# A change to a kernel

A Trainium2 kernel in raw Bass. Each change is traced through the code before it is run; then its result is given, and at the end why.

## The inputs

From the reference program:

~~~python
D_MODEL = 2048
BATCH = 1
SEQ = 256
DEPTH = 1
N_MIXERS = 2
GM_WIDTH = D_MODEL
GM_GROUPS = 8
GM_GROUP_DIM = GM_WIDTH // GM_GROUPS
GM_CHUNK = 128
NSA_HEAD_DIM = 128
NSA_HEADS = D_MODEL // NSA_HEAD_DIM
NSA_KV_HEADS = 4
NSA_GQA = NSA_HEADS // NSA_KV_HEADS
CMP_LEN = 32
CMP_STRIDE = 16
SEL_BLK = 64
SEL_TOPN = 16
SEL_LOCAL = 2
WINDOW = 512
Q_BLK = 128
FORCE = 1.0e4
NSA_Q_DIM = NSA_HEADS * NSA_HEAD_DIM
NSA_KV_DIM = NSA_KV_HEADS * NSA_HEAD_DIM
NSA_IN_DIM = NSA_Q_DIM + 6 * NSA_KV_DIM + 3 * NSA_HEADS
N_GROUPS = 4
EXP_PER_GROUP = 8
N_EXPERTS = N_GROUPS * EXP_PER_GROUP
TOP_K = 2
D_EXPERT = 512
MOE_BLK = 256
EPS = 1e-6
NEG = -1e30
kernel_name = "hybrid_gmlp_nsa_hmoe"
_drawn_inputs = setup_inputs
def setup_inputs(seed: int = 0) -> dict:
    key = jax.random.key(seed)
    keys = list(jax.random.split(key, 32))
    def nrm(shape, scale):
        return jax.random.normal(keys.pop(), shape, jnp.float32) * scale
    n_a = (DEPTH + N_MIXERS - 1) // N_MIXERS
    n_b = DEPTH // N_MIXERS
    Dh = NSA_HEAD_DIM
    return {
        "x": nrm((BATCH, SEQ, D_MODEL), 1.0),
        "norm_mix": 1.0 + nrm((DEPTH, D_MODEL), 0.02),
        "norm_ffn": 1.0 + nrm((DEPTH, D_MODEL), 0.02),
        "norm_final": 1.0 + nrm((D_MODEL,), 0.02),
        "a_w_in": nrm((n_a, D_MODEL, 2 * GM_WIDTH), D_MODEL ** -0.5),
        "a_ln_g": 1.0 + nrm((n_a, GM_WIDTH), 0.02),
        "a_ln_b": nrm((n_a, GM_WIDTH), 0.02),
        "a_w_s": nrm((n_a, GM_GROUPS, GM_CHUNK, GM_CHUNK), GM_CHUNK ** -0.5),
        "a_b_s": 1.0 + nrm((n_a, GM_GROUPS, GM_CHUNK), 0.02),
        "a_w_out": nrm((n_a, GM_WIDTH, D_MODEL), GM_WIDTH ** -0.5),
        "b_w_in": nrm((n_b, D_MODEL, NSA_IN_DIM), D_MODEL ** -0.5),
        "b_ck_pe": nrm((n_b, CMP_LEN, Dh), 0.1),
        "b_ck_w1": nrm((n_b, CMP_LEN * Dh, Dh), (CMP_LEN * Dh) ** -0.5),
        "b_ck_w2": nrm((n_b, Dh, Dh), Dh ** -0.5),
        "b_cv_pe": nrm((n_b, CMP_LEN, Dh), 0.1),
        "b_cv_w1": nrm((n_b, CMP_LEN * Dh, Dh), (CMP_LEN * Dh) ** -0.5),
        "b_cv_w2": nrm((n_b, Dh, Dh), Dh ** -0.5),
        "b_w_out": nrm((n_b, NSA_Q_DIM, D_MODEL), NSA_Q_DIM ** -0.5),
        "r_w_group": nrm((DEPTH, D_MODEL, N_GROUPS), D_MODEL ** -0.5),
        "r_b_group": nrm((DEPTH, N_GROUPS), 0.01),
        "r_w_exp": nrm((DEPTH, D_MODEL, N_EXPERTS), D_MODEL ** -0.5),
        "r_b_exp": nrm((DEPTH, N_EXPERTS), 0.01),
        "e_w_gate": nrm((DEPTH, N_EXPERTS, D_MODEL, D_EXPERT), D_MODEL ** -0.5),
        "e_w_up": nrm((DEPTH, N_EXPERTS, D_MODEL, D_EXPERT), D_MODEL ** -0.5),
        "e_w_down": nrm((DEPTH, N_EXPERTS, D_EXPERT, D_MODEL), D_EXPERT ** -0.5),
    }
def setup_inputs(seed=0):
    import zlib
    import numpy as np
    out = dict(_drawn_inputs(seed))
    spreads = {}
    factors = {'norm_final': 7.455,
     'a_ln_g': 20.812,
     'a_ln_b': 18.211,
     'a_b_s': 10.853,
     'r_b_group': 20.909,
     'r_b_exp': 16.46,
     'norm_ffn': 6.285}
    for name, (base, spread) in spreads.items():
        noise = np.random.default_rng([zlib.crc32(name.encode()), seed]).standard_normal(out[name].shape)
        drawn = base * np.exp(spread * noise) if base else spread * noise
        out[name] = jnp.asarray(drawn.astype(out[name].dtype))
    for name, factor in factors.items():
        out[name] = (out[name] * factor).astype(out[name].dtype)
    return out
~~~

## The kernel

This version passes the check below. Parts that the changes do not touch are left out, as marked.

~~~python
from contextlib import ExitStack
import concourse.bass as bass
from concourse import mybir
F32 = mybir.dt.float32
F32R = mybir.dt.float32r
I32 = mybir.dt.int32
BF16 = mybir.dt.bfloat16
ALU = mybir.AluOpType
ACT = mybir.ActivationFunctionType
AX_X = mybir.AxisListType.X
P = 128
EPS = 1e-6
CAP = 32
BIG = 1.0e30
def hybrid_layer(nc, x, norm_mix, norm_ffn, norm_final, w_in, ln_g, ln_b, w_s, b_s, w_out,
                 r_w_group, r_b_group, r_w_exp, r_b_exp, e_gate, e_up, e_down, out):
    _, T, D = x.shape
    NT = T // P
    KD = D // P
    NBLK = 512
    NB = D // NBLK
    GRP = w_s.shape[1]
    GD = D // GRP
    NGRP = r_w_group.shape[2]
    NEXP = r_w_exp.shape[2]
    EPG = NEXP // NGRP
    NR = NGRP + NEXP
    FE = e_gate.shape[3]
    FT = FE // P
    NC = 12
    KC = 4
    HC = 8
    NQ = P // CAP
    MAXP = T // CAP
    assert (NT, KD, NB, FT, NQ, GD, NGRP * EPG) == (2, 16, 4, 4, 4, 256, NEXP)
    with ExitStack() as ctx:
        def sem(name):
            return ctx.enter_context(nc.semaphore(name))
        def sb(name, shape, dt=F32, stack=ctx):
            return stack.enter_context(nc.sbuf_tensor(name, shape, dt))
        ring = sb("ring", [P, NC, 2048])
        h = sb("h", [P, NT, D])
        v = sb("v", [P, NT, D])
        ident = sb("ident", [P, P])
        iota_cap = sb("iota_cap", [P, CAP])
        before = sb("before", [P, P], BF16)
        ones_bf = sb("ones_bf", [P, P], BF16)
        ones = sb("ones", [P, P])
        w_router = sb("w_router", [P, KD, NR])
# ... lines 50 to 67 left out
        rstd_x, rms_x, ssq_x, rstd_v, std_v = (rows[:, i, :] for i in range(5))
        rstd_h, rms_h, ssq_h, rstd_o, rms_o, ssq_o = (rows[:, i, :] for i in range(5, 11))
        with ExitStack() as mixer:
            xT_hi = sb("xT_hi", [P, KD, T], F32R, mixer)
            xT_lo = sb("xT_lo", [P, KD, T], F32R, mixer)
            w_raw = sb("w_raw", [P, 4, 2, NBLK], F32, mixer)
            w_hi = sb("w_hi", [P, 2, 2, NBLK], F32R, mixer)
            w_lo = sb("w_lo", [P, 2, 2, NBLK], F32R, mixer)
            u = sb("u", [P, 2, NT, NBLK], F32, mixer)
        acc = sb("acc", [P, NT, D])
        g_final = sb("g_final", [P, D])
        xe = sb("xe", [P, NBLK])
        xeT = sb("xeT", [P, KC, NQ, CAP])
        gu = sb("gu", [P, 256])
        silu_g = sb("silu_g", [P, 2, 2 * CAP])
        hT = sb("hT", [P, 2, 2 * CAP])
        y = sb("y", [P, D])
        scatT = sb("scatT", [P, NT, P])
        y_x = sb("y_x", [CAP, D])
        scatT_x = sb("scatT_x", [CAP, NT, P])
        scat = sb("scat", [P, NT, P])
        scat_x = sb("scat_x", [P, NT, CAP])
        sel = sb("sel", [P, NT, CAP])
        iota_pass = sb("iota_pass", [P, CAP])
        lg = sb("lg", [P, NT, NR])
        rt = sb("rt", [P, 12, NT, NEXP])
        rc = sb("rc", [P, 8, NT])
        rx = sb("rx", [P, 4, NEXP])
        ws_raw = ring[:, 9, 0:GRP * P].rearrange("p (g s) -> p g s", g=GRP)
        ws_T = ring[:, 9, GRP * P:2 * GRP * P].rearrange("p (g s) -> p g s", g=GRP)
        g_ln, b_ln = ring[:, 10, :], ring[:, 11, :]
        h_T = v[:, :, :].rearrange("p a (b t) -> p (a b) t", t=T)
        bank = [ctx.enter_context(nc.psum_tensor(f"bank{i}", [P, NBLK], F32)) for i in range(8)]
        Z = [[bank[0], bank[1]], [bank[2], bank[3]]]
        X = bank[4:8]
        L = bank[6:8]
        R = bank[4]
        COUNTS = slice(128, 128 + NEXP)
        O = bank[0:4]
        XE, GU, TR, Y = bank[4], bank[5], bank[6], bank[7]
        x_in = [sem(f"x_in{q}") for q in range(NB)]
        raw_in = [sem(f"raw_in{s}") for s in range(4)]
        chunk_in = [sem(f"chunk_in{c}") for c in range(NC)]
        cols_in, cols_ps, cols_done = sem("cols_in"), sem("cols_ps"), sem("cols_done")
        ws_in, router_in, ln_in, final_in = sem("ws_in"), sem("router_in"), sem("ln_in"), sem("final_in")
        consts, ws_masked = sem("consts"), sem("ws_masked")
        xt_ps, xt_hi, xt_lo = sem("xt_ps"), sem("xt_hi"), sem("xt_lo")
        hi_done, lo_done, w_used = sem("hi_done"), sem("lo_done"), sem("w_used")
        v_ready, u_ready, y_done = sem("v_ready"), sem("u_ready"), sem("y_done")
        ln_step, ln_done, var_done, std_done = sem("ln_step"), sem("ln_done"), sem("var_done"), sem("std_done")
        wst_ps, wst_done = sem("wst_ps"), sem("wst_done")
        sv_ps, sv_done = sem("sv_ps"), sem("sv_done")
        yt_ps, yt_hi, yt_lo = sem("yt_ps"), sem("yt_hi"), sem("yt_lo")
        sumsq_x_done, rms_x_done, rstd_x_done = sem("sumsq_x_done"), sem("rms_x_done"), sem("rstd_x_done")
        h_done, sumsq_h_done = sem("h_done"), sem("sumsq_h_done")
        ht_ps, ht_act, ht_dve = sem("ht_ps"), sem("ht_act"), sem("ht_dve")
        router_w_ready, count_f_ready = sem("router_w_ready"), sem("count_f_ready")
        ssq_h_done, rms_h_done = sem("ssq_h_done"), sem("rms_h_done")
# ... lines 126 to 131 left out
        chunk_used, no_more_passes = sem("chunk_used"), sem("no_more_passes")
        out_ready_act, acc_g_done = sem("out_ready_act"), sem("acc_g_done")
        ssq_o_done, ssq_o_sum, rms_o_done, rstd_o_done, out_ready, out_stored = (
            sem("ssq_o_done"), sem("ssq_o_sum"), sem("rms_o_done"), sem("rstd_o_done"), sem("out_ready"), sem("out_stored"))
        class PassSems:
            def __init__(self, s):
# ... lines 138 to 152 left out
                self.o_free = sem(f"o_free{s}")
        first, extra = PassSems(""), PassSems("_x")
        def adds_done(n_scatters):
            return n_scatters * NT * NB + NB
        def w_in_half(col, hc):
            return w_in[0, hc * 2 * P:(hc + 1) * 2 * P, bass.ds(col, NBLK)].rearrange("(j p) n -> p j n", p=P)
        def w_out_half(col, hc):
            return w_out[0, hc * 2 * P:(hc + 1) * 2 * P, col:col + NBLK].rearrange("(j p) n -> p j n", p=P)
        def expert_chunk(e, c):
            if c < 8:
                w, k = (e_gate, e_up)[c % 2], c // 2
                return w[0, e, k * KC * P:(k + 1) * KC * P, :].rearrange("(j p) n -> p j n", p=P)
            return e_down[0, e, (c - 8) * P:(c - 7) * P, :]
        def ring_slot(c):
            return ring[:, c, :].rearrange("p (j n) -> p j n", j=KC) if c < 8 else ring[:, c, :]
        def experts(eng, run_pass, scatter, after_extra, at_start=None, before_extra=None):
            with eng.Fori(0, NEXP // NQ) as g:
                for q in range(NQ):
                    e = NQ * g + q
                    count = eng.value_load(count_i[0:1, bass.ds(e, 1)], min_val=0, max_val=T)
                    if at_start is not None:
                        with eng.If(count <= CAP):
                            at_start()
                        with eng.Else():
                            eng.nop()
                    run_pass(first, e, q, e, g)
                    with eng.If(count > CAP):
                        eng.wait_ge(extra_ready, 1)
                        eng.wait_ge(first.y, e + 1)
                        eng.wait_ge(first.o_free, NT * NB * g + NB)
                        n_extra = eng.value_load(extra_i[0:1, bass.ds(e, 1)], min_val=1, max_val=MAXP - 1)
                        n_before = eng.value_load(extra_before_i[0:1, bass.ds(e, 1)], min_val=0,
                                                  max_val=T * 2 // CAP)
                        if before_extra is not None:
                            before_extra()
                        with eng.Fori(0, n_extra) as i:
                            run_pass(extra, n_before + i, 0, e, None)
                            scatter(extra, n_before + i)
                        eng.wait_ge(extra.o_free, adds_done(n_before + n_extra))
                        after_extra()
                    with eng.Else():
                        eng.nop()
                scatter(first, g)
        block = ctx.enter_context(nc.Block())
        @block.sync
        def _(sp):
            def load_half(src, n, hc, fresh=False):
                if not fresh:
                    sp.wait_ge(lo_done, HC * n + hc - 3)
                sp.dma_start(w_raw[:, hc % 4, :, :], src).then_inc(raw_in[hc % 4], 16)
            def load_first_expert(c):
                sp.dma_start(ring_slot(c), expert_chunk(0, c)).then_inc(chunk_in[c], 16)
            for q in range(NB):
                cols = slice(q * NBLK, (q + 1) * NBLK)
                sp.dma_start(h[:, :, cols], x[0, :, cols].rearrange("(t p) d -> p t d", p=P)).then_inc(x_in[q], 16)
                load_half(w_in_half(D, q), 0, q, fresh=True)
            for n in range(2 * NB):
                col = D + n * NBLK if n < NB else (n - NB) * NBLK
                for hc in range(4 if n == 0 else 0, HC):
                    load_half(w_in_half(col, hc), n, hc)
                load_first_expert(n)
            for n in range(NB):
                for hc in range(HC):
                    load_half(w_out_half(n * NBLK, hc), 2 * NB + n, hc)
                c = 2 * NB + n
                if c == 9:
                    sp.wait_ge(sv_ps, NT * GRP // 2)
                if c == 10:
                    sp.wait_ge(ln_done, NT * NB)
                load_first_expert(c)
            sp.wait_ge(w_used, 3 * NB * HC)
            sp.dma_start(g_final[:, :], norm_final.rearrange("(a d) -> a d", a=1).partition_broadcast(P)
                         ).then_inc(final_in, 16)
            with sp.Fori(1, NEXP) as e:
                for c in range(NC):
                    if c == 0:
                        sp.wait_ge(no_more_passes, e)
                    if c in (6, 7):
                        sp.wait_ge(first.gu_ps, e)
                    elif c == NC - 1:
                        sp.wait_ge(first.y_ps, e)
                    else:
                        sp.wait_ge(chunk_used, (NC - 3) * (e - 1) + (c // 2 * 2 + 2 if c < 6 else c - 1))
                    sp.dma_start(ring_slot(c), expert_chunk(e, c)).then_inc(chunk_in[c], 16)
            for t in range(NT):
                for j in range(2):
                    sp.wait_ge((out_ready, out_ready_act)[j], t + 1)
                    cols = slice(j * D // 2, (j + 1) * D // 2)
                    sp.dma_start(out[0, t * P:(t + 1) * P, cols], acc[:, t, cols]).then_inc(out_stored, 16)
            sp.wait_ge(out_stored, 16 * NT * 2)
        @block.gpsimd
        def _(pool):
            pool.memset(ones[:, :], 1.0).then_inc(p_step, 1)
# ... lines 246 to 249 left out
            pool.dma_start(ws_raw, w_s[0].rearrange("g t s -> t g s")).then_inc(ws_in, 16)
            pool.dma_start(w_router[:, :, 0:NGRP], r_w_group[0].rearrange("(k p) n -> p k n", p=P)).then_inc(router_in, 16)
            pool.dma_start(w_router[:, :, NGRP:NR], r_w_exp[0].rearrange("(k p) n -> p k n", p=P)).then_inc(router_in, 16)
            pool.dma_start(b_router[:, 0:NGRP], r_b_group.partition_broadcast(P)).then_inc(router_in, 16)
            pool.dma_start(b_router[:, NGRP:NR], r_b_exp.partition_broadcast(P)).then_inc(router_in, 16)
            pool.dma_start(g_ln, ln_g.partition_broadcast(P)).then_inc(ln_in, 16)
            pool.dma_start(b_ln, ln_b.partition_broadcast(P)).then_inc(ln_in, 16)
            pool.affine_select(out=before[:, :], in_=ones[:, :], compare_op=ALU.is_gt, fill=0.0, base=0,
                               pattern=[[1, P]], channel_multiplier=-1).then_inc(consts, 1)
            pool.memset(ones_bf[:, :], 1.0).then_inc(consts, 1)
            pool.iota(iota_cap[:, :], pattern=[[1, CAP]], base=0, channel_multiplier=0,
                      allow_small_or_imprecise_dtypes=True).then_inc(consts, 1)
            pool.iota(iota_e[:, :, :], pattern=[[0, NT], [1, NEXP]], base=0, channel_multiplier=0,
                      allow_small_or_imprecise_dtypes=True).then_inc(consts, 1)
            pool.wait_ge(router_in, 16 * 4)
            pool.wait_ge(cols_done, 1)
# ... lines 266 to 268 left out
            pool.affine_select(out=ws_raw, in_=ws_raw, compare_op=ALU.is_ge, fill=0.0, base=0,
                               pattern=[[0, GRP], [-1, P]], channel_multiplier=1).then_inc(ws_masked, 1)
            pool.wait_ge(w_used, 3 * NB * HC)
            pool.wait_ge(h_done, NB * NT)
            for t in range(NT):
                pool.tensor_copy(acc[:, t, :], h[:, t, :]).then_inc(acc_init, 1)
            steps = [1]
            def then_step(ins):
                ins.then_inc(p_step, 1)
                steps[0] += 1
                pool.wait_ge(p_step, steps[0])
# ... lines 280 to 295 left out
        IDENT_READY, ALL_CONSTS = 2, 6
        @block.scalar
        def _(act):
            act.dma_start(col_rows[0:KD, :], norm_mix.rearrange("a (k p) -> (a k) p", p=P)).then_inc(cols_in, 16)
            act.dma_start(col_rows[KD:2 * KD, :], norm_ffn.rearrange("a (k p) -> (a k) p", p=P)).then_inc(cols_in, 16)
            act.dma_start(col_rows[2 * KD:2 * KD + GRP, :], b_s[0]).then_inc(cols_in, 16)
            act.wait_ge(cols_ps, 1)
            act.copy(cols_T[:, :], Z[0][0][:, 0:2 * KD + GRP]).then_inc(cols_done, 1)
            act.wait_ge(cols_done, 1)
            def hi_half(n, hc, fresh=False):
                if not fresh:
                    act.wait_ge(w_used, HC * n + hc - 1)
                act.wait_ge(raw_in[hc % 4], 16 * (2 * n + hc // 4 + 1))
                act.copy(w_hi[:, hc % 2, :, :], w_raw[:, hc % 4, :, :]).then_inc(hi_done, 1)
            def gelu_block(n, parity, dst, done):
                act.wait_ge(w_used, HC * (n + 1))
                for t in range(NT):
                    act.activation(dst(t), Z[parity][t][:, :], ACT.Gelu_apprx_tanh,
                                   scale=rstd_x[:, t:t + 1]).then_inc(done, 1)
            def square_x(t):
                act.activation(v[:, t, :], h[:, t, :], ACT.Square, accum_out=ssq_x[:, t:t + 1]).then_inc(sumsq_x_done, 1)
            for hc in range(HC):
                for k in (2 * hc, 2 * hc + 1):
# ... lines 319 to 355 left out
            def bias_v(i):
                g, t = i // NT * 2, i % NT
                act.wait_ge(sv_ps, i + 1)
                for j in range(2):
                    r = act.activation(v[:, t, (g + j) * GD:(g + j + 1) * GD], X[i % 4][:, j * GD:(j + 1) * GD],
                                       ACT.Identity, bias=bias_s[:, g + j:g + j + 1])
                r.then_inc(sv_done, 1)
# ... lines 363 to 372 left out
            def yT_hi(i):
                act.wait_ge(w_used, HC * (2 * NB - 1) + i + 1)
                act.wait_ge(yt_ps, i + 1)
                act.copy(xT_hi[:, 2 * i:2 * i + 2, :], X[i % 4][:, :].rearrange("p (k t) -> p k t", k=2)
                         ).then_inc(yt_hi, 1)
# ... lines 378 to 385 left out
            for hc in range(2, HC):
                hi_half(n, hc)
                if hc == 2:
                    act.activation(rows[:, 11, 0:1], eps_col[:, :], ACT.Sqrt)
                if hc in (3, 4):
                    yT_hi(HC - 2 + hc - 3)
            def sumsq_block(b):
                for t in range(NT):
                    act.wait_ge(h_done, NT * b + t + 1)
                    act.activation(u[:, 1, t, :], h[:, t, b * NBLK:(b + 1) * NBLK], ACT.Square,
                                   accum_out=sumsq_h[:, t, b:b + 1]).then_inc(sumsq_h_done, 1)
            def hT_first(b):
                act.wait_ge(ht_ps, 2 * b + 1)
                act.copy(h_T[:, 4 * b:4 * b + 2, :], X[0][:, :].rearrange("p (k t) -> p k t", k=2)).then_inc(ht_act, 1)
            for b in range(NB - 1):
                n = 2 * NB + 1 + b
                for hc in range(HC):
                    hi_half(n, hc)
                    if hc == 2:
                        sumsq_block(b)
                    if hc == 5:
                        hT_first(b)
            sumsq_block(NB - 1)
            hT_first(NB - 1)
            act.wait_ge(ssq_h_done, 1)
            act.activation(rms_h, ssq_h, ACT.Sqrt, scale=1.0 / D, bias=eps_col[:, :]).then_inc(rms_h_done, 1)
            act.activation(rows[:, 11, 0:1], eps_col[:, :], ACT.Exp)
            for i in range(2):
                act.wait_ge(exp_in, i + 1)
                src = (rt[:, 1, :, 0:NGRP], rc[:, 4, :])[i]
                act.activation((rt[:, 2, :, 0:NGRP], rc[:, 5, :])[i], src, ACT.Exp).then_inc(exp_done, 1)
            def run_pass(s, n, q, e, g):
                act.activation(rows[:, 11, 0:1], eps_col[:, :], ACT.Silu)
                act.wait_ge(s.xe_ps, n + 1)
                act.copy(xe[:, :], XE[:, :]).then_inc(s.xe, 1)
                act.wait_ge(s.gu_ps, n + 1)
                act.copy(gu[:, :], GU[:, 0:256]).then_inc(s.gu, 1)
                act.wait_ge(s.tr_ps, n + 1)
                act.activation(silu_g[:, :, :], TR[:, 0:256].rearrange("p (b c) -> p b c", b=2)[:, :, 0:2 * CAP],
                               ACT.Silu).then_inc(s.silu, 1)
                act.wait_ge(s.y_ps, n + 1)
                dst = y[q * CAP:(q + 1) * CAP, :] if s is first else y_x[:, :]
                for j in range(NB):
                    ins = act.copy(dst[:, j * NBLK:(j + 1) * NBLK], Y[j * CAP:(j + 1) * CAP, :])
                ins.then_inc(s.y, 1)
            def scatter(s, m):
                act.wait_ge(s.scat_ps, m + 1)
                if s is first:
                    act.copy(scatT[:, :, :], XE[:, 0:NT * P].rearrange("p (a t) -> p a t", a=NT)).then_inc(s.scatT, 1)
                else:
                    act.copy(scatT_x[:, :, :], XE[0:CAP, 0:NT * P].rearrange("p (a t) -> p a t", a=NT)
                             ).then_inc(s.scatT, 1)
            act.wait_ge(counts_ready, 1)
            experts(act, run_pass, scatter, after_extra=lambda: act.sem_inc(extras_over, 1))
            for t in range(NT):
                for j in range(NB):
                    act.wait_ge(first.o_free, adds_done(NEXP // NQ - 1) + NB * t + j + 1)
                    act.activation(ring[:, t, j * NBLK:(j + 1) * NBLK], acc[:, t, j * NBLK:(j + 1) * NBLK], ACT.Square,
                                   accum_out=sumsq_o[:, t, j:j + 1]).then_inc(ssq_o_done, 1)
                if t == 0:
                    act.activation(rows[:, 11, 0:1], eps_col[:, :], ACT.Sqrt)
            for t in range(NT):
                act.wait_ge(ssq_o_sum, t + 1)
                act.activation(rms_o[:, t:t + 1], ssq_o[:, t:t + 1], ACT.Sqrt, scale=1.0 / D,
                               bias=eps_col[:, :]).then_inc(rms_o_done, 1)
                act.wait_ge(rstd_o_done, t + 1)
                act.activation(acc[:, t, D // 2:D], h[:, t, D // 2:D], ACT.Copy, scale=rstd_o[:, t:t + 1]
                               ).then_inc(out_ready_act, 1)
        @block.vector
        def _(dve):
# ... lines 456 to 458 left out
            def lo_half(n, hc):
                dve.wait_ge(hi_done, HC * n + hc + 1)
                dve.tensor_tensor(w_lo[:, hc % 2, :, :], w_raw[:, hc % 4, :, :],
                                  w_hi[:, hc % 2, :, :].bitcast(F32), ALU.subtract).then_inc(lo_done, 1)
# ... lines 463 to 491 left out
            def norm_v(t, b):
                cols = slice(b * NBLK, (b + 1) * NBLK)
                dve.scalar_tensor_tensor(out=v[:, t, cols], in0=v[:, t, cols], scalar=v_mean_var[:, t, 0:1],
                                         in1=g_ln[:, cols], op0=ALU.subtract, op1=ALU.mult).then_inc(ln_step, 1)
                dve.wait_ge(ln_step, NT * NB + 2 + NB * t + b)
                dve.scalar_tensor_tensor(out=v[:, t, cols], in0=v[:, t, cols], scalar=rstd_v[:, t:t + 1],
                                         in1=b_ln[:, cols], op0=ALU.mult, op1=ALU.add).then_inc(ln_done, 1)
# ... lines 499 to 503 left out
            def gate_v(b):
                for t in range(NT):
                    dve.wait_ge(u_ready, NT * b + t + 1)
                    dve.wait_ge(sv_done, NT * (b + 1))
                    cols = slice(b * NBLK, (b + 1) * NBLK)
                    dve.tensor_tensor(v[:, t, cols], u[:, b % 2, t, :], v[:, t, cols], ALU.mult).then_inc(y_done, 1)
# ... lines 510 to 514 left out
            def yT_lo(i):
                dve.wait_ge(yt_hi, i + 1)
                dve.tensor_tensor(xT_lo[:, 2 * i:2 * i + 2, :], X[i % 4][:, :].rearrange("p (k t) -> p k t", k=2),
                                  xT_hi[:, 2 * i:2 * i + 2, :].bitcast(F32), ALU.subtract).then_inc(yt_lo, 1)
# ... lines 519 to 525 left out
            n = 2 * NB
            for hc in range(HC):
                lo_half(n, hc)
                if hc == 1:
                    gate_v(3)
                if hc in (3, 4):
                    yT_lo(HC - 2 + hc - 3)
            def hT_second(b):
                dve.wait_ge(ht_ps, 2 * b + 2)
                dve.tensor_copy(h_T[:, 4 * b + 2:4 * b + 4, :], X[1][:, :].rearrange("p (k t) -> p k t", k=2)
                                ).then_inc(ht_dve, 1)
            def add_x(b):
                dve.wait_ge(w_used, HC * (2 * NB + b + 1))
                for t in range(NT):
                    cols = slice(b * NBLK, (b + 1) * NBLK)
                    dve.tensor_tensor(h[:, t, cols], Z[b % 2][t][:, :], h[:, t, cols], ALU.add).then_inc(h_done, 1)
            for b in range(NB - 1):
                n = 2 * NB + 1 + b
                for hc in range(HC):
# ... lines 545 to 555 left out
            def then_step(ins):
                ins.then_inc(r_step, 1)
                steps[0] += 1
                dve.wait_ge(r_step, steps[0])
            def bc(ap, n):
                return ap.unsqueeze(2).to_broadcast([P, NT, n])
            def first_of(onehot, values, best, n, scratch):
                then_step(dve.tensor_tensor(scratch, values, bc(best, n), ALU.is_equal))
                then_step(dve.scalar_tensor_tensor(out=scratch, in0=scratch, scalar=-1000.0, in1=iota_e[:, :, 0:n],
                                                   op0=ALU.mult, op1=ALU.add))
                then_step(dve.tensor_reduce(rc[:, 7, :], scratch, AX_X, ALU.min))
                then_step(dve.tensor_tensor(onehot, scratch, bc(rc[:, 7, :], n), ALU.is_equal))
# ... lines 568 to 579 left out
            then_step(dve.tensor_reduce(g_max, lg_g, AX_X, ALU.max))
            dve.tensor_tensor(rt[:, 1, :, 0:NGRP], lg_g, bc(g_max, NGRP), ALU.subtract).then_inc(exp_in, 1)
            group_hot = rt[:, 0, :, 0:NGRP]
            first_of(group_hot, lg_g, g_max, NGRP, rt[:, 3, :, 0:NGRP])
# ... lines 584 to 615 left out
            dve.wait_ge(count_f_ready, 1)
            def run_pass(s, n, q, e, g):
                iota = iota_cap
                if s is extra:
                    iota = iota_pass
                    dve.tensor_scalar(iota_pass[:, :], iota_pass[:, :], float(CAP), None, ALU.add
                                      ).then_inc(iota_moved, 1)
                    dve.wait_ge(iota_moved, n + 1)
                for t in range(NT):
                    rank = rank_of[:, t, bass.ds(e, 1)]
                    dve.tensor_scalar(sel[:, t, :], iota[:, :], rank, rstd_h[:, t:t + 1], ALU.is_equal, ALU.mult)
                    dst = scat[:, t, q * CAP:(q + 1) * CAP] if s is first else scat_x[:, t, :]
                    ins = dve.tensor_scalar(dst, iota[:, :], rank, weight_of[:, t, bass.ds(e, 1)],
                                            ALU.is_equal, ALU.mult)
                ins.then_inc(s.sel, 1)
                dve.wait_ge(s.xeT_ps, n + 1)
                dve.tensor_tensor(xeT[:, :, :, :], TR[:, :].rearrange("p (b j c) -> p b j c", b=KC, j=NQ),
                                  g_ffn.rearrange("p (j b) -> p b j", b=KC).unsqueeze(3).to_broadcast([P, KC, NQ, CAP]),
                                  ALU.mult).then_inc(s.xeT, 1)
                dve.wait_ge(s.silu, n + 1)
                dve.tensor_tensor(hT[:, :, :], silu_g[:, :, :],
                                  TR[:, 0:256].rearrange("p (b c) -> p b c", b=2)[:, :, 2 * CAP:4 * CAP],
                                  ALU.mult).then_inc(s.hT, 1)
            def scatter(s, m):
                for t in range(NT):
                    for j in range(NB):
                        dve.wait_ge(s.scattered, NT * NB * m + NB * t + j + 1)
                        cols = slice(j * NBLK, (j + 1) * NBLK)
                        dve.tensor_tensor(acc[:, t, cols], O[j][:, :], acc[:, t, cols], ALU.add).then_inc(s.o_free, 1)
            dve.wait_ge(acc_init, NT)
            def first_ranks():
                dve.tensor_copy(iota_pass[:, :], iota_cap[:, :])
                dve.drain()
            experts(dve, run_pass, scatter, after_extra=lambda: dve.sem_inc(extras_over, 1),
                    before_extra=first_ranks)
            dve.wait_ge(final_in, 16)
            dve.wait_ge(first.xe_ps, NEXP)
            for t in range(NT):
                for j in range(NB):
                    cols = slice(j * NBLK, (j + 1) * NBLK)
                    dve.wait_ge(first.o_free, adds_done(NEXP // NQ - 1) + NB * t + j + 1)
                    dve.tensor_tensor(h[:, t, cols], acc[:, t, cols], g_final[:, cols], ALU.mult).then_inc(acc_g_done, 1)
            for t in range(NT):
                dve.wait_ge(ssq_o_done, NB * (t + 1))
# ... lines 660 to 667 left out
        def _(pe):
# ... lines 669 to 672 left out
            def transpose_x(k):
                pe.wait_ge(x_in[k * P // NBLK], 16)
                if k >= 4:
                    pe.wait_ge(xt_lo, k - 3)
                for t in range(NT):
                    ins = pe.transpose(X[k % 4][:, t * P:(t + 1) * P], h[:, t, k * P:(k + 1) * P], ident[:, :])
                ins.then_inc(xt_ps, 1)
            def column_block(n, parity, ready=None, midway=None):
                for hc in range(HC):
                    pe.wait_ge(lo_done, HC * n + hc + 1)
                    for j in range(2):
# ... lines 684 to 686 left out
                        for t in range(NT):
                            toks = slice(t * P, (t + 1) * P)
                            for part, (a, b) in enumerate(((xT_hi, w_hi), (xT_hi, w_lo), (xT_lo, w_hi))):
                                ins = pe.matmul(Z[parity][t][:, :], a[:, k, toks], b[:, hc % 2, j, :],
                                                start=(k == 0 and part == 0), stop=(k == KD - 1 and part == 2))
                    ins.then_inc(w_used, 1)
                    if midway is not None:
                        midway(hc)
# ... lines 695 to 697 left out
            def next_x(hc):
                for k in (2 * hc + 4, 2 * hc + 5):
                    if k < KD:
                        transpose_x(k)
            column_block(0, 0, lambda k: pe.wait_ge(xt_lo, k + 1), next_x)
            column_block(1, 1)
            pe.wait_ge(ws_masked, 1)
            pe.wait_ge(xt_lo, KD)
            for i in range(GRP // 2):
                for j in range(2):
# ... lines 708 to 713 left out
            def mix_v(i):
                g, t = i // NT * 2, i % NT
                if i == 0:
                    pe.wait_ge(wst_done, GRP // 2)
                    pe.wait_ge(ln_done, NT * NB)
                if i >= 4:
                    pe.wait_ge(sv_done, i - 3)
                for j in range(2):
                    ins = pe.matmul(X[i % 4][:, j * GD:(j + 1) * GD], ws_T[:, g + j, :],
                                    v[:, t, (g + j) * GD:(g + j + 1) * GD], start=True, stop=True)
                ins.then_inc(sv_ps, 1)
            pe.wait_ge(u_ready, NT)
            column_block(NB + 2, 0, midway=mix_v)
            def transpose_y(i):
                pe.wait_ge(y_done, NT * (i // 2 + 1))
                if i < 4:
                    pe.wait_ge(sv_done, NT * GRP // 2)
                else:
                    pe.wait_ge(yt_lo, i - 3)
                for j in range(2):
                    for t in range(NT):
                        ins = pe.transpose(X[i % 4][:, j * T + t * P:j * T + (t + 1) * P],
                                           v[:, t, (2 * i + j) * P:(2 * i + j + 1) * P], ident[:, :])
                ins.then_inc(yt_ps, 1)
            pe.wait_ge(u_ready, 2 * NT)
            column_block(NB + 3, 1, midway=lambda hc: transpose_y(hc) if hc < HC - 2 else None)
            def transpose_h(b):
                pe.wait_ge(h_done, NT * (b + 1))
                pe.wait_ge(yt_lo, KD // 2)
                if b:
                    pe.wait_ge(ht_act, b)
                    pe.wait_ge(ht_dve, b)
                for i in range(2):
# ... lines 747 to 750 left out
                                               h[:, t, k * P:(k + 1) * P], ident[:, :])
                    ins.then_inc(ht_ps, 1)
            def logits(b):
                if b == 0:
                    pe.wait_ge(router_w_ready, 1)
                pe.wait_ge(ht_act, b + 1)
                pe.wait_ge(ht_dve, b + 1)
                for t in range(NT):
                    for k in range(4 * b, 4 * b + 4):
                        ins = pe.matmul(L[t][:, 0:NR], h_T[:, k, t * P:(t + 1) * P], w_router[:, k, :],
                                        start=(k == 0), stop=(k == KD - 1))
                    if b == NB - 1:
                        ins.then_inc(logits_ps, 1)
            for b in range(NB):
                def midway(hc):
                    if b == 0 and hc in (1, 2):
                        transpose_y(HC - 2 + hc - 1)
                    if b and hc == 3:
                        transpose_h(b - 1)
                    if b and hc == 6:
                        logits(b - 1)
                if b < 2:
                    pe.wait_ge(u_ready, NT * (b + 3))
                else:
                    pe.wait_ge(h_done, NT * (b - 1))
                column_block(2 * NB + b, b % 2, (lambda k: pe.wait_ge(yt_lo, k // 2 + 1)) if b == 0 else None, midway)
            transpose_h(NB - 1)
            logits(NB - 1)
# ... lines 779 to 783 left out
            pe.matmul(R[:, COUNTS], ones_bf[:, :], mask[:, 0, :], start=True, stop=False)
            pe.matmul(R[:, COUNTS], ones_bf[:, :], mask[:, 1, :], start=False, stop=True).then_inc(ranks_ps, 1)
            def run_pass(s, n, q, e, g):
                is_first = s is first
                pe.wait_ge(s.sel, n + 1)
                for t in range(NT):
                    for j in range(NB):
                        ins = pe.matmul(XE[j * CAP:(j + 1) * CAP, :], sel[:, t, :],
                                        h[:, t, j * NBLK:(j + 1) * NBLK], start=(t == 0), stop=(t == NT - 1))
                ins.then_inc(s.xe_ps, 1)
                pe.wait_ge(s.xe, n + 1)
                for b in range(KC):
                    ins = pe.transpose(TR[:, b * P:(b + 1) * P], xe[:, b * P:(b + 1) * P], ident[:, :])
                ins.then_inc(s.xeT_ps, 1)
                pe.wait_ge(s.xeT, n + 1)
                for kc in range(FT):
                    if is_first:
                        pe.wait_ge(chunk_in[2 * kc], 16 * (n + 1))
                        pe.wait_ge(chunk_in[2 * kc + 1], 16 * (n + 1))
                    for kk in range(KC):
                        for c in range(NQ):
                            half = kk * FE + (c % 2) * 256
                            ins = pe.matmul(GU[c * CAP:(c + 1) * CAP, 0:256], xeT[:, kk, kc, :],
                                            ring[:, 2 * kc + c // 2, half:half + 256],
                                            start=(kc == 0 and kk == 0), stop=(kc == FT - 1 and kk == KC - 1))
                    if is_first and kc < FT - 1:
                        ins.then_inc(chunk_used, 2)
                ins.then_inc(s.gu_ps, 1)
                if is_first and q == NQ - 1:
                    transpose_scat(first)
                pe.wait_ge(s.gu, n + 1)
                for b in range(2):
                    ins = pe.transpose(TR[:, b * P:(b + 1) * P], gu[:, b * P:(b + 1) * P], ident[:, :])
                ins.then_inc(s.tr_ps, 1)
                pe.wait_ge(s.hT, n + 1)
                for f in range(FT):
                    if is_first:
                        pe.wait_ge(chunk_in[8 + f], 16 * (n + 1))
                    for j in range(NB):
                        ins = pe.matmul(Y[j * CAP:(j + 1) * CAP, :], hT[:, f % 2, (f // 2) * CAP:(f // 2 + 1) * CAP],
                                        ring[:, 8 + f, j * NBLK:(j + 1) * NBLK], start=(f == 0), stop=(f == FT - 1))
                    if is_first and f < FT - 1:
                        ins.then_inc(chunk_used, 1)
                ins.then_inc(s.y_ps, 1)
                if not is_first:
                    transpose_scat(extra)
            def transpose_scat(s):
                for t in range(NT):
                    if s is first:
                        ins = pe.transpose(XE[:, t * P:(t + 1) * P], scat[:, t, :], ident[:, :])
                    else:
                        ins = pe.transpose(XE[0:CAP, t * P:(t + 1) * P], scat_x[:, t, :], ident[:, :])
                ins.then_inc(s.scat_ps, 1)
            def scatter(s, m):
                a, b = (scatT, y) if s is first else (scatT_x, y_x)
                pe.wait_ge(s.scatT, m + 1)
                pe.wait_ge(s.y, NQ * (m + 1) if s is first else m + 1)
                for t in range(NT):
                    for j in range(NB):
                        pe.wait_ge(s.o_free, NT * NB * m + NB * t + j + 1)
                        pe.matmul(O[j][:, :], a[:, t, :], b[:, j * NBLK:(j + 1) * NBLK],
                                  start=True, stop=True).then_inc(s.scattered, 1)
            pe.wait_ge(counts_ready, 1)
            experts(pe, run_pass, scatter, at_start=lambda: pe.sem_inc(no_more_passes, 1),
                    after_extra=lambda: pe.sem_inc(no_more_passes, 1))
_INS = ["x", "norm_mix", "norm_ffn", "norm_final", "a_w_in", "a_ln_g", "a_ln_b", "a_w_s", "a_b_s", "a_w_out",
        "r_w_group", "r_b_group", "r_w_exp", "r_b_exp", "e_w_gate", "e_w_up", "e_w_down"]
def kernel(**inputs):
# ... lines 852 to 856 left out
    for name in _INS:
        a = _np.ascontiguousarray(inputs[name])
        arrays[f"in_{name}"] = a
        args.append(nc.dram_tensor(f"in_{name}", a.shape, mybir.dt.from_np(a.dtype), kind="ExternalInput").ap())
    out = nc.dram_tensor("out_h", inputs["x"].shape, F32, kind="ExternalOutput").ap()
# ... lines 862 to 865 left out
~~~

## The check

Each version is built for the chip and then run in the instruction-level simulator with its race detector on. The run must end, and the outputs must be finite and agree with the reference within bounds. A version can fail by a data race, a semaphore race, a deadlock, NaN or inf, wrong values, a read of memory that it has not written, or a refusal by the build. The simulator fills memory that was never written with NaN and refuses most reads of bytes that still belong to an earlier tile.

## Change 1, to the kernel above

~~~diff
--- before.py
+++ after.py
@@ -29,6 +29,7 @@
     FT = FE // P
     NC = 12
     KC = 4
+    NDBL = 6
     HC = 8
     NQ = P // CAP
     MAXP = T // CAP
@@ -74,29 +75,32 @@
             w_hi = sb("w_hi", [P, 2, 2, NBLK], F32R, mixer)
             w_lo = sb("w_lo", [P, 2, 2, NBLK], F32R, mixer)
             u = sb("u", [P, 2, NT, NBLK], F32, mixer)
+            h_T = u[:, 0, :, :].rearrange("p a (b t) -> p (a b) t", t=T)
+            square = u[:, 1, :, :]
         acc = sb("acc", [P, NT, D])
-        g_final = sb("g_final", [P, D])
-        xe = sb("xe", [P, NBLK])
+        late = sb("late", [P, 4, 2048])
+        y = sb("y", [P, D])
         xeT = sb("xeT", [P, KC, NQ, CAP])
         gu = sb("gu", [P, 256])
         silu_g = sb("silu_g", [P, 2, 2 * CAP])
         hT = sb("hT", [P, 2, 2 * CAP])
-        y = sb("y", [P, D])
         scatT = sb("scatT", [P, NT, P])
-        y_x = sb("y_x", [CAP, D])
         scatT_x = sb("scatT_x", [CAP, NT, P])
         scat = sb("scat", [P, NT, P])
         scat_x = sb("scat_x", [P, NT, CAP])
         sel = sb("sel", [P, NT, CAP])
         iota_pass = sb("iota_pass", [P, CAP])
-        lg = sb("lg", [P, NT, NR])
-        rt = sb("rt", [P, 12, NT, NEXP])
-        rc = sb("rc", [P, 8, NT])
-        rx = sb("rx", [P, 4, NEXP])
+        with ExitStack() as router:
+            lg = sb("lg", [P, NT, NR], F32, router)
+            rt = sb("rt", [P, 12, NT, NEXP], F32, router)
+            rc = sb("rc", [P, 8, NT], F32, router)
+            rx = sb("rx", [P, 4, NEXP], F32, router)
+        y_x = sb("y_x", [CAP, D])
+        xe = w_router[:, :, :].rearrange("p k n -> p (k n)")[:, 0:NBLK]
+        g_final = ring[:, 0, :]
         ws_raw = ring[:, 9, 0:GRP * P].rearrange("p (g s) -> p g s", g=GRP)
         ws_T = ring[:, 9, GRP * P:2 * GRP * P].rearrange("p (g s) -> p g s", g=GRP)
         g_ln, b_ln = ring[:, 10, :], ring[:, 11, :]
-        h_T = v[:, :, :].rearrange("p a (b t) -> p (a b) t", t=T)
         bank = [ctx.enter_context(nc.psum_tensor(f"bank{i}", [P, NBLK], F32)) for i in range(8)]
         Z = [[bank[0], bank[1]], [bank[2], bank[3]]]
         X = bank[4:8]
@@ -108,6 +112,7 @@
         x_in = [sem(f"x_in{q}") for q in range(NB)]
         raw_in = [sem(f"raw_in{s}") for s in range(4)]
         chunk_in = [sem(f"chunk_in{c}") for c in range(NC)]
+        chunk_in_odd = [sem(f"chunk_in_odd{c}") for c in range(NDBL)]
         cols_in, cols_ps, cols_done = sem("cols_in"), sem("cols_ps"), sem("cols_done")
         ws_in, router_in, ln_in, final_in = sem("ws_in"), sem("router_in"), sem("ln_in"), sem("final_in")
         consts, ws_masked = sem("consts"), sem("ws_masked")
@@ -163,8 +168,20 @@
                 w, k = (e_gate, e_up)[c % 2], c // 2
                 return w[0, e, k * KC * P:(k + 1) * KC * P, :].rearrange("(j p) n -> p j n", p=P)
             return e_down[0, e, (c - 8) * P:(c - 7) * P, :]
-        def ring_slot(c):
-            return ring[:, c, :].rearrange("p (j n) -> p j n", j=KC) if c < 8 else ring[:, c, :]
+        def slot_of(c, odd):
+            if odd and c < NDBL:
+                return v[:, c, :] if c < NT else late[:, c - NT, :]
+            return ring[:, c, :]
+        def load_chunk(sp, e, c, odd):
+            dst = slot_of(c, odd)
+            if c < 8:
+                dst = dst.rearrange("p (j n) -> p j n", j=KC)
+            sp.dma_start(dst, expert_chunk(e, c)).then_inc((chunk_in_odd if odd and c < NDBL else chunk_in)[c], 16)
+        def wait_chunk(pe, c, g, q):
+            if c >= NDBL:
+                pe.wait_ge(chunk_in[c], 16 * (NQ * g + q + 1))
+            else:
+                pe.wait_ge((chunk_in, chunk_in_odd)[q % 2][c], 16 * (NQ // 2 * g + q // 2 + 1))
         def experts(eng, run_pass, scatter, after_extra, at_start=None, before_extra=None):
             with eng.Fori(0, NEXP // NQ) as g:
                 for q in range(NQ):
@@ -186,7 +203,7 @@
                         if before_extra is not None:
                             before_extra()
                         with eng.Fori(0, n_extra) as i:
-                            run_pass(extra, n_before + i, 0, e, None)
+                            run_pass(extra, n_before + i, q, e, g)
                             scatter(extra, n_before + i)
                         eng.wait_ge(extra.o_free, adds_done(n_before + n_extra))
                         after_extra()
@@ -200,8 +217,6 @@
                 if not fresh:
                     sp.wait_ge(lo_done, HC * n + hc - 3)
                 sp.dma_start(w_raw[:, hc % 4, :, :], src).then_inc(raw_in[hc % 4], 16)
-            def load_first_expert(c):
-                sp.dma_start(ring_slot(c), expert_chunk(0, c)).then_inc(chunk_in[c], 16)
             for q in range(NB):
                 cols = slice(q * NBLK, (q + 1) * NBLK)
                 sp.dma_start(h[:, :, cols], x[0, :, cols].rearrange("(t p) d -> p t d", p=P)).then_inc(x_in[q], 16)
@@ -210,7 +225,7 @@
                 col = D + n * NBLK if n < NB else (n - NB) * NBLK
                 for hc in range(4 if n == 0 else 0, HC):
                     load_half(w_in_half(col, hc), n, hc)
-                load_first_expert(n)
+                load_chunk(sp, 0, n, False)
             for n in range(NB):
                 for hc in range(HC):
                     load_half(w_out_half(n * NBLK, hc), 2 * NB + n, hc)
@@ -219,21 +234,35 @@
                     sp.wait_ge(sv_ps, NT * GRP // 2)
                 if c == 10:
                     sp.wait_ge(ln_done, NT * NB)
-                load_first_expert(c)
-            sp.wait_ge(w_used, 3 * NB * HC)
-            sp.dma_start(g_final[:, :], norm_final.rearrange("(a d) -> a d", a=1).partition_broadcast(P)
-                         ).then_inc(final_in, 16)
-            with sp.Fori(1, NEXP) as e:
-                for c in range(NC):
+                load_chunk(sp, 0, c, False)
+                if n in (1, 2):
+                    if n == 1:
+                        sp.wait_ge(yt_ps, KD // 2)
+                    load_chunk(sp, 1, n - 1, True)
+            def load_expert(e, odd):
+                is_1 = isinstance(e, int)
+                for c in range(NT if is_1 else 0, NC):
                     if c == 0:
+                        sp.wait_ge(no_more_passes, e - 1)
+                    if c == NDBL:
                         sp.wait_ge(no_more_passes, e)
-                    if c in (6, 7):
+                    if c < NDBL:
+                        if not is_1:
+                            sp.wait_ge(chunk_used, (NC - 3) * (e - 2) + c // 2 * 2 + 2)
+                    elif c < 8:
                         sp.wait_ge(first.gu_ps, e)
                     elif c == NC - 1:
                         sp.wait_ge(first.y_ps, e)
                     else:
-                        sp.wait_ge(chunk_used, (NC - 3) * (e - 1) + (c // 2 * 2 + 2 if c < 6 else c - 1))
-                    sp.dma_start(ring_slot(c), expert_chunk(e, c)).then_inc(chunk_in[c], 16)
+                        sp.wait_ge(chunk_used, (NC - 3) * (e - 1) + c - 1)
+                    load_chunk(sp, e, c, odd)
+            sp.wait_ge(w_used, 3 * NB * HC)
+            load_expert(1, True)
+            with sp.Fori(1, NEXP // 2) as m:
+                load_expert(2 * m, False)
+                load_expert(2 * m + 1, True)
+            sp.dma_start(g_final, norm_final.rearrange("(a d) -> a d", a=1).partition_broadcast(P)
+                         ).then_inc(final_in, 16)
             for t in range(NT):
                 for j in range(2):
                     sp.wait_ge((out_ready, out_ready_act)[j], t + 1)
@@ -392,11 +421,11 @@
             def sumsq_block(b):
                 for t in range(NT):
                     act.wait_ge(h_done, NT * b + t + 1)
-                    act.activation(u[:, 1, t, :], h[:, t, b * NBLK:(b + 1) * NBLK], ACT.Square,
+                    act.activation(square[:, t, :], h[:, t, b * NBLK:(b + 1) * NBLK], ACT.Square,
                                    accum_out=sumsq_h[:, t, b:b + 1]).then_inc(sumsq_h_done, 1)
             def hT_first(b):
                 act.wait_ge(ht_ps, 2 * b + 1)
-                act.copy(h_T[:, 4 * b:4 * b + 2, :], X[0][:, :].rearrange("p (k t) -> p k t", k=2)).then_inc(ht_act, 1)
+                act.copy(h_T[:, 0:2, :], X[0][:, :].rearrange("p (k t) -> p k t", k=2)).then_inc(ht_act, 1)
             for b in range(NB - 1):
                 n = 2 * NB + 1 + b
                 for hc in range(HC):
@@ -417,7 +446,7 @@
             def run_pass(s, n, q, e, g):
                 act.activation(rows[:, 11, 0:1], eps_col[:, :], ACT.Silu)
                 act.wait_ge(s.xe_ps, n + 1)
-                act.copy(xe[:, :], XE[:, :]).then_inc(s.xe, 1)
+                act.copy(xe, XE[:, :]).then_inc(s.xe, 1)
                 act.wait_ge(s.gu_ps, n + 1)
                 act.copy(gu[:, :], GU[:, 0:256]).then_inc(s.gu, 1)
                 act.wait_ge(s.tr_ps, n + 1)
@@ -440,7 +469,7 @@
             for t in range(NT):
                 for j in range(NB):
                     act.wait_ge(first.o_free, adds_done(NEXP // NQ - 1) + NB * t + j + 1)
-                    act.activation(ring[:, t, j * NBLK:(j + 1) * NBLK], acc[:, t, j * NBLK:(j + 1) * NBLK], ACT.Square,
+                    act.activation(ring[:, 1 + t, j * NBLK:(j + 1) * NBLK], acc[:, t, j * NBLK:(j + 1) * NBLK], ACT.Square,
                                    accum_out=sumsq_o[:, t, j:j + 1]).then_inc(ssq_o_done, 1)
                 if t == 0:
                     act.activation(rows[:, 11, 0:1], eps_col[:, :], ACT.Sqrt)
@@ -532,7 +561,7 @@
                     yT_lo(HC - 2 + hc - 3)
             def hT_second(b):
                 dve.wait_ge(ht_ps, 2 * b + 2)
-                dve.tensor_copy(h_T[:, 4 * b + 2:4 * b + 4, :], X[1][:, :].rearrange("p (k t) -> p k t", k=2)
+                dve.tensor_copy(h_T[:, 2:4, :], X[1][:, :].rearrange("p (k t) -> p k t", k=2)
                                 ).then_inc(ht_dve, 1)
             def add_x(b):
                 dve.wait_ge(w_used, HC * (2 * NB + b + 1))
@@ -757,7 +786,7 @@
                 pe.wait_ge(ht_dve, b + 1)
                 for t in range(NT):
                     for k in range(4 * b, 4 * b + 4):
-                        ins = pe.matmul(L[t][:, 0:NR], h_T[:, k, t * P:(t + 1) * P], w_router[:, k, :],
+                        ins = pe.matmul(L[t][:, 0:NR], h_T[:, k - 4 * b, t * P:(t + 1) * P], w_router[:, k, :],
                                         start=(k == 0), stop=(k == KD - 1))
                     if b == NB - 1:
                         ins.then_inc(logits_ps, 1)
@@ -798,13 +827,13 @@
                 pe.wait_ge(s.xeT, n + 1)
                 for kc in range(FT):
                     if is_first:
-                        pe.wait_ge(chunk_in[2 * kc], 16 * (n + 1))
-                        pe.wait_ge(chunk_in[2 * kc + 1], 16 * (n + 1))
+                        wait_chunk(pe, 2 * kc, g, q)
+                        wait_chunk(pe, 2 * kc + 1, g, q)
                     for kk in range(KC):
                         for c in range(NQ):
                             half = kk * FE + (c % 2) * 256
                             ins = pe.matmul(GU[c * CAP:(c + 1) * CAP, 0:256], xeT[:, kk, kc, :],
-                                            ring[:, 2 * kc + c // 2, half:half + 256],
+                                            slot_of(2 * kc + c // 2, q % 2)[:, half:half + 256],
                                             start=(kc == 0 and kk == 0), stop=(kc == FT - 1 and kk == KC - 1))
                     if is_first and kc < FT - 1:
                         ins.then_inc(chunk_used, 2)
@@ -818,7 +847,7 @@
                 pe.wait_ge(s.hT, n + 1)
                 for f in range(FT):
                     if is_first:
-                        pe.wait_ge(chunk_in[8 + f], 16 * (n + 1))
+                        wait_chunk(pe, 8 + f, g, q)
                     for j in range(NB):
                         ins = pe.matmul(Y[j * CAP:(j + 1) * CAP, :], hT[:, f % 2, (f // 2) * CAP:(f // 2 + 1) * CAP],
                                         ring[:, 8 + f, j * NBLK:(j + 1) * NBLK], start=(f == 0), stop=(f == FT - 1))
~~~

### Trace

1. The hunks, in order.
 - `NDBL = 6` is new.
 - `h_T` moves from `v` to `u[:, 0]` with four k-blocks. `square` names `u[:, 1]`.
 - `late` [P,4,2048] is new, `y` moves up, and lg/rt/rc/rx sit in a `router` stack that closes before `y_x`.
 - `xe` becomes the first 512 floats of `w_router`, and `g_final` becomes ring slot 0.
 - Six `chunk_in_odd` semaphores, `slot_of`, `load_chunk` and `wait_chunk` are added.
 - Extra passes receive q and g.
 - The sync queue preloads expert 1, then loads pairs of experts. The g_final load goes last.
 - The final Square scratch moves to ring slots 1 and 2. hT_first, hT_second and logits index blocks 0:4. The PE reads weights through `slot_of`.

2. Layout, from the base of the mixer region.
 - xT_hi 0..16384, xT_lo ..32768, w_raw ..49152, w_hi ..57344, w_lo ..65536, u ..73728.
 - New: acc 0..16384, late ..49152, y ..57344, xeT ..59392, gu ..60416, silu_g ..60928, hT ..61440, scatT ..62464, scatT_x ..63488, scat ..64512, scat_x ..64768, sel ..65024, iota_pass ..65152.
 - Router: lg ..65440, rt ..68512, rc ..68576, rx ..69088.
 - y_x restarts at 65152 and ends at 73344. That is below 73728, so the peak does not grow.

3. Can `h_T` (65536..69632) clash with the last use of u[:, 0]? Its last mixer reader is `gate_v(2)` on DVE. `hT_first(0)` waits `ht_ps` 1. That transpose follows `pe.wait_ge(h_done, NT)`, and h_done comes from `add_x(0)`, later in DVE's FIFO. `add_x(0)` itself waits `w_used` 72, and the y transposes behind that needed every `y_done`. Ordered.

4. `h_T` is now reused for each b. Could `hT_first(1)` overwrite blocks that `logits(0)` still reads? PE order is transpose_h(0) at block b=1 hc 3, logits(0) at hc 6, transpose_h(1) at b=2 hc 3. At the end, logits(2) is at b=3 hc 6, then transpose_h(3), then logits(3). The Trainium skill's tensor engine page says matmuls start and complete in program order, and its transposes are matmuls. So `ht_ps` of b implies logits(b-1) has finished. Index `k - 4 * b` gives 0..3, and the writes cover 0:2 (ScalarE) and 2:4 (VectorE). Every block read was written.

5. rt, rc and rx overlie `h_T`. A write before logits(3) ends would race. Visible rt writes follow the `g_max` reduce over `lg_g` for both t, which needs both logits banks. lg lies in w_lo's tail, whose last readers are column-block matmuls ahead of logits(3). The exact `logits_ps` wait is in the left-out 568 to 579, so that line stays unseen.

6. y_x overlies lg, rt, rc and rx. It is written only in an extra pass, after `extra_ready`, after `s.sel`, and so after DVE's router code. `rank_of` and `weight_of` are read afterwards. Their storage is left out. If they were rt slices they would be destroyed, but no printed line says so, and persistent buffers such as `mask` and `count_i` are in the same left-out group. This remains a residual doubt.

7. xe over w_router: 16*36 = 576 floats hold 512. The first write waits `xe_ps` 1, which follows logits(3) on PE, the last reader of w_router. `xe[:, b*P:...]` is a legal fp32 SBUF operand.

8. Expert 1 in v. `sp.wait_ge(yt_ps, KD // 2)` means 8 transposes complete, and they are v's last readers. Is there a deadlock? transpose_y(6) and (7) run in column block 8 at hc 1 and 2, and gate_v(3) runs at DVE hc 1 of block 8. The sync queue has by then issued all of blocks 8 and 9, so everything needed is already queued. With h_T gone from v, nothing else touches it.

9. Expert 1 chunks 2..5 go to late[0..3], over xT_lo and w_raw, after `w_used` 96. PE's last block had waited `lo_done` 96, DVE had waited `hi_done`, and yt_lo was waited as well. All readers and writers of both tensors are finished.

10. Release counts. A first pass adds 2*3 + 3 = 9 to `chunk_used`.
 - e=2, c=0: no_more_passes 1, chunk_used 0+2. This frees expert 0's ring slot.
 - e=3, c=5: chunk_used 9+6 = 15, after expert 1's kc=2.
 - e=17, c=4: 135+6. This is expert 15's kc=2.
 - e=31, c=8: 270+7; c=6 waits gu_ps 31; c=11 waits y_ps 31.

 Each matches the previous holder of its slot.

11. Extra passes of expert e read `slot_of(..., q % 2)`, and q parity equals e parity since NQ is 4. The overwrite by e+2 waits no_more_passes e+1. PE gives that last increment either at e's start, when there are no extras, or after `extra.o_free` shows them all done. The shared slots 6..11 for e+1 also wait e+1 at c==6. The early sequencer increment carries no completion meaning alone, but chunk_used, gu_ps or y_ps from the matmuls supplies it.

12. Arrival counts. For n = 4g+q, c<6 needs 16*(2g+q//2+1). n=0 gives 16 on chunk_in; n=1 gives 16 on chunk_in_odd; n=2 gives 32 on chunk_in; n=31 (g=7, q=3) gives 16*16 = 256 on odd. Each parity has 16 loads. Slots 6..11 get 32 loads and wait n+1. Can two loads on one semaphore be in flight together? The next is issued only after the PE waited for the former and released it, so the DMA page's shared-semaphore hazard does not arise.

13. Could the sync queue block the PE? It issues all of expert e before waiting on gu_ps of e for e+1. The c<6 waits for e need only e-2. There is no cycle. The g_final load needs nothing from the final phase.

14. g_final in ring slot 0: the last user is expert 30. load_expert(31) has waited no_more_passes 31 and gu_ps 31, covering its first and extra passes. `dve.wait_ge(final_in, 16)` guards the read. Square scratch in slots 1 and 2 is written after the final group's o_free. Expert 31 puts chunks 1 and 2 elsewhere, so no DMA targets them, and slot 0 is not touched.

15. `e - 1` and `(NC - 3) * (e - 2)` with e = 2*m or 2*m+1 are the same affine kind as `NQ * g + q`, and the int test separates expert 1. The run_pass bodies use q only for first-pass destinations and parity.

16. Nothing found orders badly. The riskiest new access is the reload of the parity slots for e+2 beside extra passes of e, closed by `sp.wait_ge(no_more_passes, e - 1)` with the chunk_used wait. Next are the unseen homes of the router results under y_x. The forecast is a pass.

Verdict before the run: it passes the check (chance of passing: 87 in 100).

### Result

The version passed the check.

## Why change 1 passed

A near version failed with a data race:

~~~text
RaceCondition: Single-core race (core 0)
WRITE(ring) without proper synchronization with prior op WRITE(ring) that updates final_in to 16, but this WRITE only waited on final_in >= 0. The prior op is SDMA packets on HWDGE queue of SP (qSPDynamicHW) engines 0,1,2,3,4,5,6,7,8,9,10,11,12,13,14,15 (#484 on engine 0).
Prior Instruction I-408 :  SP DMACopy out=[dt.float32@ring_set:[[24576, 128], [1, 2048]]] in=[dt.float32@in_norm_final_set:[[0, 128], [1, 2048]]] queue=qSPDynamicHW mode=Copy oob_is_err=True cce_op=AluOpType.bypass single_packet=False ant_dge_precooked=True  update:S[final_in]+=16
[cut]
~~~

From that version to this one:

~~~diff
--- before.py
+++ after.py
@@ -470,5 +470,5 @@
                 for j in range(NB):
                     act.wait_ge(first.o_free, adds_done(NEXP // NQ - 1) + NB * t + j + 1)
-                    act.activation(ring[:, t, j * NBLK:(j + 1) * NBLK], acc[:, t, j * NBLK:(j + 1) * NBLK], ACT.Square,
+                    act.activation(ring[:, 1 + t, j * NBLK:(j + 1) * NBLK], acc[:, t, j * NBLK:(j + 1) * NBLK], ACT.Square,
                                    accum_out=sumsq_o[:, t, j:j + 1]).then_inc(ssq_o_done, 1)
                 if t == 0:
~~~

The easiest place to break is ring slot 0 after the expert loop. It now holds `g_final = ring[:, 0, :]`, loaded by DMA after `load_expert(31)`. ScalarE still dumps its final Square results into the ring, and it has no wait on `final_in`. Only `dve.wait_ge(final_in, 16)` exists, and it orders VectorE alone.

The near version wrote `ring[:, t, ...]`, so t = 0 hit slot 0. Its message names the norm_final DMA (I-408) and a later WRITE(ring) that waited only on `final_in >= 0`. The cut message does not print the second instruction; it is likely that Square.

In the parent kernel `g_final` was its own tensor, which protected the same lines. Here `ring[:, 1 + t, ...]` sends the scratch to slots 1 and 2.

Those slots are free. Expert 31 is odd, so `slot_of` puts its chunks 1 and 2 in `v` and `late`. Expert 30 read them last. ScalarE first waits o_free 7 * 8 + 4 + 1 = 61, an add that follows a scatter matmul the PE issued after expert 30. The tensor engine page says matmuls complete in program order.

The deciding rule, that an engine's write to bytes that a DMA of the sync queue writes needs a wait between them, comes from the message. The effect on a chip was not run.

The trace in hindsight. The forecast was right. Step 14 decided it: it places `g_final` in slot 0, the Square scratch in slots 1 and 2, and expert 31's chunks elsewhere. Step 16 ranked the reload of the parity slots as riskier; its counts in steps 10 to 12 recount correctly.

Step 15 is false in "use q only for first-pass destinations and parity": the PE body also tests `if is_first and q == NQ - 1`, and `wait_chunk` uses `q // 2`. Both are behind `is_first`, so extra passes are unaffected.

Steps 5 and 6 rested on left-out lines for `logits_ps` and the storage of `rank_of`. The pass shows no race on the router overlay in that run. Whether the `y_x` overlay was exercised depends on an expert count above CAP, which is not printed.

To carry over. When a separate buffer becomes a slice of a ring, list every later writer of that slot, scratch outputs included, and check that each either is ordered after the new load and after its readers or uses another slot; a wait on the reading engine does not by itself order a different engine.
